# A change to a kernel

A Trainium2 kernel in raw Bass. Each change is traced through the code before it is run; then its result is given, and at the end why.

## The inputs

From the reference program:

~~~python
D_MODEL = 1024
BATCH = 1
SEQ = 256
DEPTH = 2
GRID_W = 64
CTX_LEN = 256
EPS = 1e-6
ROPE_THETA = 10000.0
Q_BLOCK = 128
FOURIER_WIDTH = D_MODEL // 4
FOURIER_GROUPS = 4
FOURIER_GROUP_DIM = FOURIER_WIDTH // FOURIER_GROUPS
DIFF_WIDTH = D_MODEL - FOURIER_WIDTH
DIFF_HEAD_DIM = 64
DIFF_V_DIM = 2 * DIFF_HEAD_DIM
DIFF_HEADS = DIFF_WIDTH // DIFF_V_DIM
IN_WIDTH_EVEN = 3 * DIFF_WIDTH + FOURIER_WIDTH
ATTN_SCALE = DIFF_HEAD_DIM ** -0.5
LAMBDA_STD = 0.1
CONV_WIDTH = 31
D_FF = -(-8 * D_MODEL // (3 * 256)) * 256
HEAD_DIM = 64
CONV_CH = 256
CONV_WIDTH_2 = 3
HGRN_HEADS = 4
HGRN_DK = 64
HGRN_DV = 64
HGRN_QK = HGRN_HEADS * HGRN_DK
HGRN_WIDTH = HGRN_HEADS * HGRN_DV
CHUNK = 64
FOX_HEADS = 8
FOX_WIDTH = FOX_HEADS * HEAD_DIM
MIX_WIDTH = CONV_CH + HGRN_WIDTH + FOX_WIDTH
MIX_IN_SIZES = (CONV_CH, CONV_CH, CONV_CH,
                HGRN_QK, HGRN_QK, HGRN_WIDTH, HGRN_WIDTH,
                FOX_WIDTH, FOX_WIDTH, FOX_WIDTH, FOX_HEADS)
D_FF_2 = 2816
def setup_inputs(seed=0):
    out = dict(first_inputs(seed))
    for name, value in second_inputs(seed + 1).items():
        if name != "x":
            out[name + "_2"] = value
    return out
def setup_inputs(seed=0):
    import zlib
    import numpy as np
    out = dict(_drawn_inputs(seed))
    spreads = {}
    factors = {'ev_lambda_q2': 8.0,
     'od_pw1_b': 6.774,
     'od_dw_b': 3.988,
     'od_ln_b': 5.133,
     'od_pw2_b': 3.319,
     'ffn1_norm_2': 3.728,
     'hgrn_out_gain_2': 7.802,
     'fox_q_gain_2': 8.0,
     'fox_k_gain_2': 8.0,
     'ffn2_norm_2': 5.632}
    for name, (base, spread) in spreads.items():
        noise = np.random.default_rng([zlib.crc32(name.encode()), seed]).standard_normal(out[name].shape)
        drawn = base * np.exp(spread * noise) if base else spread * noise
        out[name] = __import__('jax').numpy.asarray(drawn.astype(out[name].dtype))
    for name, factor in factors.items():
        out[name] = (out[name] * factor).astype(out[name].dtype)
    return out
~~~

## The kernel

This version passes the check below. Parts that the changes do not touch are left out, as marked.

~~~python
from contextlib import ExitStack
import numpy as np
import concourse.bass as bass
from concourse import mybir
F32 = mybir.dt.float32
F32R = mybir.dt.float32r
U8 = mybir.dt.uint8
ALU = mybir.AluOpType
ACT = mybir.ActivationFunctionType
AX = mybir.AxisListType
P = 128
D = 1024
KD = D // P
T = 2
S = T * P
FF = 2816
KF = FF // P
NC = KF // 2
HALF = 256
CH = 2 * HALF
SLAB = 2048
RING = 4
EPS = 1e-6
GRID_W, ROPE_THETA, HD = 64, 10000.0, 64
DW, FW = 768, 256
VD = 128
HEADS1 = DW // VD
LAMBDA_INIT = 0.8 - 0.6
TAPS = 31
FOX_H, HG_H = 8, 4
MIX_IN = 3336
# ... lines 32 to 38 stand in the diff
    "ln_rows": "ln_centred ln_mean ln_normed ln_rstd ln_var",
    "hg_gates": "hg_abs hg_1e hg_lf hg_b hg_q2t hg_k2t",
    "hg_levels": "hg_dec hg_tail hg_q hg_q1 hg_q2",
    "hg_heads": "hg_sum hg_var hg_rstd hg_og hg_normed hg_gated",
    "fox_gates": "fox_abs fox_1e fox_logf fox_bias fox_c",
    "fox_scales": "fox_sum fox_var fox_rstd fox_normed",
    "fox_statistics": "fox_s fox_max fox_inv",
    "modulations": "mods modc",
# ... lines 47 to 53 stand in the diff
    "fox_squares": "fox_sq fox_std",
    "ln_squares": "ln_silu ln_sq ln_std",
}
SEMAPHORE = {mark: sem for sem, marks in SHARED.items() for mark in marks.split()}
class Counts:
    def __init__(self, nc, ctx, known):
        self.nc, self.ctx, self.known = nc, ctx, known
        self.sems, self.n, self.table = {}, {}, {}
    def sem(self, name):
        name = SEMAPHORE.get(name, name)
        if name not in self.sems:
            self.sems[name] = self.ctx.enter_context(self.nc.semaphore(name))
        return self.sems[name]
    def up(self, name, key=0, step=1):
        assert (name, key) not in self.table, (name, key)
        shared = SEMAPHORE.get(name, name)
        self.n[shared] = self.n.get(shared, 0) + step
        self.table[name, key] = self.n[shared]
        return self.sem(name), step
    def at(self, name, key=0):
        return self.sem(name), 1 if self.known is None else self.known[name, key]
def row_tiles(w):
    return w.rearrange("(k p) n -> p k n", p=P)
def weight_slabs(A):
    slabs, first, dense = [], {}, []
    def add(parts, split=True):
        slabs.append((len(dense) if split else None, parts))
        if split:
            dense.append(len(slabs) - 1)
    def up_slab(wa, ca, wb, cb, half):
        va, vb = row_tiles(wa), row_tiles(wb)
        ks = slice(4 * half, 4 * half + 4)
        def parts(slot):
# ... lines 87 to 126 stand in the diff
    for mod in (2, 3, 4, 5):
        for s in range(4):
            ada(1, mod, s)
    down("down2", A["od_pw2_w"][0, :, :])
    chunks("up2", NC, A["ffn_w1"][1, :, :], 0, A["ffn_w3"][1, :, :], 0)
    down("down3", A["ffn_w2"][1, :, :])
    p = 3
    for l in range(2):
        for kind in ("ffn1", "mix", "ffn2"):
# ... lines 136 to 142 stand in the diff
                w = A[f"{kind}_w_in_2"][l, :, :]
                chunks(f"up{p}", NC, w, 0, w, FF)
                p += 1
                down(f"down{p}", A[f"{kind}_w_out_2"][l, :, :])
    return slabs, first, dense
COLS5 = [(0, HALF), (512, 2304), (768, 1024), (1280, 1536), (1792, 2048)]
DOWN0 = (3, 0, 1, 2)
# ... lines 150 to 152 left out
DOWNS = [(4, 0), (NC, 1), (4, 0), (NC, 1), (NC, None), (4, None), (NC, None), (NC, None), (4, None), (NC, None)]
SHIFTED = {0: (0, 2), 1: (1, 0), 2: (1, 2)}
# ... lines 155 to 166 left out
def program(nc, A, out, known):
    ctx = ExitStack()
    with ctx:
        counts = Counts(nc, ctx, known)
        up, at = counts.up, counts.at
        used_bytes = [-(-nc.sbuf_base // 32) * 32]
        def tile_at(name, shape, offset, dt=F32):
            return nc.alloc_sbuf_tensor_at(name, list(shape), dt, offset=offset)
        def place(name, shape, dt=F32, bytes_=4):
# ... lines 176 to 179 left out
        raw = [place(f"raw{r}", [P, SLAB]) for r in range(RING)]
        hi = [place(f"hi{r}", [P, SLAB], F32R) for r in range(RING)]
        lo = [place(f"lo{r}", [P, SLAB], F32R) for r in range(RING)]
        X = place("X", [P, T, D])
# ... lines 184 to 187 left out
        XN = place("XN", [P, T, D])
# ... lines 189 to 196 left out
        COLS = place("COLS", [P, A["cols"].shape[1]])
        CS = place("CS", [P, KD, 32])
        MODS = place("MODS", [P, 2, 4, KD])
        MODC = place("MODC", [P, 2, KD])
# ... lines 201 to 205 left out
        ST = place("ST", [P, 64])
        SUM = place("SUM", [P, P + 2])
        SUBG = place("SUBG", [P, 8])
        LAM = place("LAM", [P, 8])
        SS = place("SS", [P, T, 8])
        assert used_bytes[0] <= nc.sbuf_usable_end, used_bytes[0]
        bank = [ctx.enter_context(nc.psum_tensor(f"bank{b}", [P, 512], F32)) for b in range(8)]
        acc = [[bank[4 + 2 * t + n] for n in range(2)] for t in range(T)]
        tok = [slice(t * P, (t + 1) * P) for t in range(T)]
        ROW = tile_at("ROW", [P, D], gate_at + 8192)
# ... lines 216 to 227 left out
        CX = tile_at("CX", [P, T, D], ht_at + 36864)
        QT = tile_at("QT", [P, HEADS1, S], ht_at + 36864)
        ROPE = tile_at("ROPE", [P, T, 2, 32], ht_at + 43008)
        LQ = tile_at("LQ", [P, 4, HD], ht_at + 43520)
        KT = [tile_at(f"KT{i}", [P, 2, 2 * S], (gate_at + 4096, tmp_at + 12288, row_at)[i]) for i in range(3)]
# ... lines 233 to 241 left out
        DWW = tile_at("DWW", [P, KD, 32], ht_at + 37888)
# ... lines 243 to 246 left out
        UM = tile_at("UM", [P, T, MIX_IN - FOX_H], ht_at)
# ... lines 248 to 261 left out
        CU = tile_at("CU", [P, T, HALF], gate_at + 4096)
        CUT = tile_at("CUT", [P, 2, S + 4], gate_at + 6144)
        CBT = tile_at("CBT", [P, 2, S], gate_at + 8256)
# ... lines 265 to 279 left out
        def col(name, n=KD):
            return COLS[:, vec[name]:vec[name] + n]
        slabs, first, dense = weight_slabs(A)
        quarter_at = {g: key[1:] for key, g in first.items() if key[0] == "ada"}
        o_cx, o_cb, o_cc, o_hq, o_hf, o_hv, o_hg, o_fq, o_fk, o_fv = 0, 256, 512, 768, 1024, 1280, 1536, 1792, 2304, 2816
        def tensor_engine(pe):
# ... lines 286 to 293 left out
            def half_chunk(d, half, groups, signal=True):
                r = ready(d)
                for k in range(4):
                    kk = 4 * half + k
                    wh, wl = hi[r][:, k * CH:(k + 1) * CH], lo[r][:, k * CH:(k + 1) * CH]
# ... lines 299 to 302 left out
                return last
            def ada_slab(l, mod, s, b):
# ... lines 305 to 323 stand in the diff
                pe.matmul(b[:, :], SUM[0:99, 0:P], ROW[0:99, h * 512:(h + 1) * 512], start=True,
                          stop=True).then_inc(*up("gate_sum", (l, mod, h)))
# ... lines 326 to 334 left out
            for s in range(4):
                ada_slab(0, 0, s, bank[s // 2])
            pe.wait_ge(*at("small_in", 1))
            pe.wait_ge(*at("xn_in", (0, 1)))
            columns_of("x_turned", XN, (4, 5, 6, 7), KD)
# ... lines 340 to 348 stand in the diff
                for h in range(2):
                    for t in range(T):
                        last = pe.transpose(b[:, h * S + t * P:h * S + (t + 1) * P], src[:, t, o + h * P:o + (h + 1) * P],
# ... lines 352 to 354 left out
            N = len(units)
            scored = ((4, 5), (0, 1))
            def diff_scores(u):
                h, t = units[u]
                if u >= 2:
                    pe.wait_ge(*at("diff_exp", (u - 2, 1)))
                for c in range(2):
                    cs = slice(c * HD, (c + 1) * HD)
                    last = pe.matmul(bank[scored[u % 2][c]][:, :], QT[cs, h, tok[t]], KT[h // 2][cs, h % 2, :], start=True,
                                     stop=True)
                last.then_inc(*up("diff_scored", u))
# ... lines 366 to 397 left out
            for c in (2, 3, 4):
# ... lines 399 to 404 left out
                else:
                    pe.wait_ge(*at("row", (0, c - 1, 1)))
# ... lines 407 to 430 left out
                pe.wait_ge(*at("row", (0, c, 0)))
# ... lines 432 to 482 left out
            def turn_pair(i, b):
                pe.wait_ge(*at("diff_normed", i))
# ... lines 485 to 488 left out
                last.then_inc(*up("o_turned", i))
            for u in range(N):
# ... lines 491 to 503 stand in the diff
                    pe.wait_ge(*at("o_full", 3))
                    turn_pair(0, bank[7])
# ... lines 506 to 508 left out
            diff_values(N - 1)
            def turn(p, t):
                rows = XN if p in SHIFTED else X
                if p in SHIFTED:
                    pe.wait_ge(*at("normed", (p, t)))
# ... lines 514 to 523 left out
            def down(p, xh, xl, late, order=None, before=None):
                nslab, d = DOWNS[p][0], first[f"down{p}"]
                order = order or range(nslab)
# ... lines 527 to 776 left out
            def fox(l):
                units = [(h, t) for h in range(FOX_H) for t in range(T)]
                N = len(units)
# ... lines 780 to 837 left out
            def conv3(l):
                yield
                for n in range(2):
# ... lines 841 to 845 left out
                    for k in range(2):
                        for t in range(T):
                            src = CU[:, t, k * P:(k + 1) * P] if n == 0 else UM[:, t, o_cb + k * P:o_cb + (k + 1) * P]
# ... lines 849 to 901 left out
        def scalar_engine(act):
            def split(d):
                if d >= len(dense):
                    return
                g, r = dense[d], d % RING
                act.wait_ge(*at(f"landed{g % RING}", (g, 1)))
                if d >= RING:
                    act.wait_ge(*at("used", d - RING))
                act.activation(hi[r][:, :], raw[g % RING][:, :], ACT.Copy).then_inc(*up("hi", d))
            def ada_row(l, mod, h, b):
                if h == 0 and (l, mod) != (0, 0):
# ... lines 913 to 915 left out
                    else:
                        act.wait_ge(*at("ada_turned", before))
                act.wait_ge(*at("ada_used", (l, mod, 2 * h + 1)))
                act.activation(ROW[0:98, h * CH:(h + 1) * CH], b[0:98, :], ACT.Copy).then_inc(*up("row", (l, mod, h)))
            def gate_bias(l, mod):
                act.dma_start(ROW[98:99, :], A["ada_b"][l:l + 1, mod * D:(mod + 1) * D]).then_inc(*up("bias", (l, mod), 16))
# ... lines 922 to 924 left out
            def high(name, i, dst, src, made):
                act.wait_ge(*made)
                act.activation(dst, src, ACT.Copy).then_inc(*up(name, i))
            act.dma_start(COLS[:, :], A["cols"]).then_inc(*up("cols_in", 0, 16))
# ... lines 929 to 935 stand in the diff
            junk = FULL[:, 0:4, :].rearrange("p k s -> p (k s)")
            def squares(n, src, loaded):
                act.wait_ge(*at(loaded))
# ... lines 939 to 950 stand in the diff
                if i % 2 == 0:
# ... lines 952 to 957 stand in the diff
            act.wait_ge(*at("ada_turned", (0, 1)))
            gate_bias(0, 2)
            d = first["w_in"]
            def from_x(c):
                a, b2 = COLS5[c]
                b = bank[2] if c == 1 else bank[0]
                act.wait_ge(*(at("used", d + 2 * c + 1) if c < 2 else at("x_pass", c)))
                if c == 1:
                    act.activation(UROW[:, 0, a:a + HALF], b[:, 0:HALF], ACT.Copy)
                    last = act.activation(UROW[:, 0, b2:b2 + HALF], b[:, HALF:CH], ACT.Copy)
                else:
                    last = act.activation(UROW[:, 0, a:a + CH], b[:, :], ACT.Copy)
                last.then_inc(*up("uc_act", (c, "x")))
            def from_ctx(c):
                o = COLS5[c][0] - DW
                act.wait_ge(*at("used", d + 2 * c + 1))
                act.activation(CROW[:, 0, o:o + CH], bank[2][:, :], ACT.Copy).then_inc(*up("uc_act", (c, "c")))
            def heads(n, b):
                i = (n - 3) // 2
                dst, scale = (QT[:, 2 * n:2 * n + 2, :], HD ** -0.5) if n < 3 else                     (KT[i][:, :, S:2 * S], 1.0) if n % 2 else (KT[i][:, :, 0:S], 1.0)
                act.wait_ge(*at("heads_turned", n))
                act.activation(dst, b[:, :].rearrange("p (h s) -> p h s", h=2), ACT.Copy,
                               scale=scale).then_inc(*up("heads_act", n))
            from_x(0)
# ... lines 982 to 985 left out
            act.wait_ge(*at("c_turned", 3))
            act.dma_start(ROPE[:, :, :, :], A["rope"]).then_inc(*up("rope_in", 0, 16))
# ... lines 988 to 1023 stand in the diff
            def diff_softmax(u):
                j = u % 2
                st = ST[:, 8 * j:8 * j + 8]
                act.wait_ge(*at("diff_max", (u, 1)))
                if u >= 2:
                    act.wait_ge(*at("diff_turned", u - 2))
                for c, pb in ((0, P0[j]), (1, P1[j])):
                    act.activation(pb[:, :], bank[scored[j][c]][:, :], ACT.Exp, bias=st[:, c:c + 1],
                                   accum_out=st[:, 4 + c:5 + c]).then_inc(*up("diff_exp", (u, c)))
# ... lines 1033 to 1039 left out
            def diff_values(u):
                h, t = units[u]
                act.wait_ge(*at("diff_out", u))
                if u >= 1:
                    act.wait_ge(*at("diff_sq", u - 1))
                act.activation(OSQ[:, :], OROW[:, t, h * P:(h + 1) * P], ACT.Square,
                               accum_out=SS[:, t, h:h + 1]).then_inc(*up("diff_sq", u))
# ... lines 1047 to 1055 stand in the diff
                    act.wait_ge(*at("four_t", step))
                    act.activation(U1[:, step, :], b[:, :], ACT.Copy).then_inc(*up("four_u", step))
                elif step == 2:
                    act.wait_ge(*at("four_c"))
                    act.activation(ZT[:, :, :], b[:, :].rearrange("p (m s) -> p m s", m=2), ACT.Copy).then_inc(*up("four_z"))
            def o_high(i):
# ... lines 1062 to 1067 stand in the diff
            for g in range(4):
                o = (g % 2) * HD
                act.dma_start(WB[o:o + HD, g // 2, o:o + HD], A["ev_fourier_w"][0, g, :, :]).then_inc(*up("four_w", g, 16))
            for u in range(N):
                if u + 1 < N:
                    diff_softmax(u + 1)
                diff_turn(u)
                if 1 <= u <= 3:
# ... lines 1076 to 1087 stand in the diff
            o_high(2)
            split(d + 12)
            split(d + 13)
            def rows(p, t):
                if p != 3 and p not in SHIFTED:
                    return
                st = ST[:, 2 + t:3 + t] if p == 3 else ST[:, t:t + 1]
                act.wait_ge(*at("added", (p, t)))
                act.activation(XN[:, t, :], X[:, t, :], ACT.Square, accum_out=st).then_inc(*up("sq", (p, t)))
                act.wait_ge(*at("var", (p, t)))
                act.activation(st, st, ACT.Sqrt).then_inc(*up("std", (p, t)))
# ... lines 1099 to 1102 left out
            def down(p, late):
                nslab, d = DOWNS[p][0], first[f"down{p}"]
                for s in range(nslab - 3):
                    if late is not None and s == 0:
                        late()
                    split(d + s + RING)
                rows(p, 0)
                if p < 9:
                    turn(p, 0)
                split(d + nslab - 3 + RING)
                split(d + nslab - 2 + RING)
                rows(p, 1)
            def first_chunk(p):
# ... lines 1116 to 1118 left out
                if p not in SHIFTED:
                    for t in range(T):
                        act.activation(XN[:, t, :], X[:, t, :], ACT.Square,
                                       accum_out=ST[:, t:t + 1]).then_inc(*up("sq2", (p, t)))
                    act.wait_ge(*at("var2", p))
                    act.activation(ST[:, 0:T], ST[:, 0:T], ACT.Sqrt).then_inc(*up("std2", p))
                split(d + RING)
            def ffn(p):
# ... lines 1127 to 1139 left out
                for c in range(NC):
                    if c == 0:
                        first_chunk(p)
                        if p not in SHIFTED:
                            act.wait_ge(*at("rstd2", p))
# ... lines 1145 to 1152 left out
                    for t in range(T):
                        act.activation(SG[:, t, :], bank[2 * (c % 2) + t][:, 0:HALF], ACT.Silu,
                                       scale=1.0 if p in SHIFTED else ST[:, t:t + 1]).then_inc(*up("gated_ffn", (f, c, t)))
                    split(d + 2 * c + 1 + RING)
                if p == 2:
                    act.wait_ge(*at("added", (p, 1)))
                    act.dma_start(GATE[:, 0, :], A["final_g"].partition_broadcast(P)).then_inc(*up("final_in", 0, 16))
# ... lines 1160 to 1198 left out
            def build(i):
                if i < len(TAP_GROUPS):
                    if i >= 4:
                        act.wait_ge(*at("tapped", (i - 4, len(TAP_GROUPS[i - 4]) - 1)))
                    for n, (k, j) in enumerate(TAP_GROUPS[i]):
                        act.activation(DIAG[i % 4][:, n, :], IDENT[:, :], ACT.Identity,
                                       scale=DWW[:, k, j:j + 1]).then_inc(*up("diag", (i, n)))
# ... lines 1206 to 1209 left out
            for i, taps in enumerate(TAP_GROUPS):
                jobs(2)
                for n, (k, j) in enumerate(taps):
                    if j == TAPS - 1:
                        act.wait_ge(*at("tapped", (i, n)))
                        act.activation(CV[:, k, :], bank[k % 4][:, 0:S], ACT.Identity,
                                       bias=col("od_dw_b")[:, k:k + 1]).then_inc(*up("conv_act", k))
# ... lines 1217 to 1227 left out
            for t in range(T):
                act.wait_ge(*at("ln_normed", t))
                for k in range(KD):
                    last = act.activation(FULL[:, k, tok[t]], CV[:, k, tok[t]], ACT.Silu, scale=col("od_ln_g")[:, k:k + 1],
                                          bias=col("od_ln_b")[:, k:k + 1])
# ... lines 1233 to 1297 left out
            def fox(l):
                N = FOX_H * T
# ... lines 1300 to 1336 left out
            def conv3(l):
                yield
                for n in range(2):
                    act.wait_ge(*at("c3_rows", (l, n)))
                    act.wait_ge(*at("c3_pad"))
                    dst = (CUT[:, :, 2:2 + S], CBT[:, :, :])[n]
# ... lines 1343 to 1346 left out
            def mix(p):
                l, d = MIXES[p], first[f"up{p}"]
                jobs = background([fox_decay(l), hgrn_decay(l)])
                for c in range(6):
                    if c == 0:
                        first_chunk(p)
                        act.wait_ge(*at("rstd2", p))
# ... lines 1354 to 1357 left out
                    act.activation(UM[:, 0, c * CH:(c + 1) * CH], bank[2 * (c % 2)][:, :], ACT.Identity,
                                   scale=ST[:, 0:1]).then_inc(*up("um_act", (l, c)))
# ... lines 1360 to 1366 left out
                act.activation(UM[:, 0, 6 * CH:6 * CH + HALF], bank[0][:, 0:HALF], ACT.Identity,
                               scale=ST[:, 0:1]).then_inc(*up("um_act", (l, 6)))
# ... lines 1369 to 1376 left out
            for l in range(2):
                if l == 0:
                    act.wait_ge(*at("lb_diff"))
                    act.activation(LB[:, 3:5, :], LB[:, 1:3, :], ACT.Exp).then_inc(*up("lb_exp"))
# ... lines 1381 to 1383 left out
        def vector_engine(dve):
            def split(d):
                if d >= len(dense):
                    return
                g, r = dense[d], d % RING
                dve.wait_ge(*at(f"landed{g % RING}", (g, 1)))
                if d >= RING:
                    dve.wait_ge(*at("used", d - RING))
                dve.wait_ge(*at("hi", d))
                dve.tensor_tensor(lo[r][:, :], raw[g % RING][:, :], hi[r][:, :].bitcast(F32), ALU.subtract).then_inc(*up("lo", d))
            def ada_mods(l, mod, b):
                n = (0, 1, None, 2, 3)[mod]
                sums = b[:, 0:2 * KD].rearrange("p (k c) -> p k c", c=2)
                o = vec[f"ada_b{l}"] + mod * KD
                bias = COLS[:, o:o + KD]
                dve.wait_ge(*at("ada_turned", (l, mod)))
                if l == 0 and n < 2:
                    dve.tensor_tensor(MODC[:, n, :], sums[:, :, 1], bias, ALU.add).then_inc(*up("modc", (n, 0)))
                dve.tensor_tensor(MODS[:, l, n, :], sums[:, :, 0], bias, ALU.add).then_inc(*up("mods", (l, n, 0)))
                if n % 2:
                    gain = col(f"mix{l}" if n == 1 else f"ffn{l}")
# ... lines 1405 to 1414 stand in the diff
            def columns_of(name, banks, n, gains, shifts, h, l, k0=0, key=lambda i: i, between=None):
                for i in range(n // 2):
                    b = bank[banks[i % len(banks)]]
                    dve.wait_ge(*at(f"{name}_turned", key(i)))
                    for k in (2 * i, 2 * i + 1):
                        src = b[:, (k % 2) * S:(k % 2 + 1) * S]
                        if shifts is not None:
                            m = dve.tensor_scalar(FULL[:, k, :], src, gains[:, k:k + 1], shifts[:, k:k + 1], ALU.mult, ALU.add)
                        else:
                            m = dve.tensor_copy(FULL[:, k, :], src)
                        m.then_inc(*up(f"{name}_full", key(k)))
                    if between is not None:
# ... lines 1427 to 1449 stand in the diff
                b = bank[3] if c == 1 else bank[1]
                dve.wait_ge(*(at("used", d + 2 * c + 1) if c < 2 else at("x_pass", c)))
                if c == 1:
                    dve.tensor_copy(UROW[:, 1, a:a + HALF], b[:, 0:HALF])
                    last = dve.tensor_copy(UROW[:, 1, b2:b2 + HALF], b[:, HALF:CH])
                else:
                    last = dve.tensor_copy(UROW[:, 1, a:a + CH], b[:, :])
                last.then_inc(*up("uc_dve", (c, "x")))
            def from_ctx(c):
                o = COLS5[c][0] - DW
                dve.wait_ge(*at("used", d + 2 * c + 1))
                dve.tensor_copy(CROW[:, 1, o:o + CH], bank[3][:, :]).then_inc(*up("uc_dve", (c, "c")))
            def rotate(c, cc):
                part = UROW[:, :, cc:cc + HALF].rearrange("p t (h x d) -> p t h x d", h=4, x=2)
                x1, x2 = part[:, :, :, 0, :], part[:, :, :, 1, :]
                cos = ROPE[:, :, 0:1, :].broadcast_to([P, T, 4, 32])
                sin = ROPE[:, :, 1:2, :].broadcast_to([P, T, 4, 32])
                dve.wait_ge(*at("uc_act", (c, "x")))
                dve.wait_ge(*at("uc_dve", (c, "x")))
                if cc:
                    dve.wait_ge(*at("roped", cc - HALF))
                else:
                    dve.wait_ge(*at("rope_in"))
                for dst, u, v in ((TURNED[0], x1, cos), (TURNED[1], x2, sin), (TURNED[2], x1, sin), (TURNED[3], x2, cos)):
                    last = dve.tensor_tensor(dst[:, :, :, :], u, v, ALU.mult)
                last.then_inc(*up("rope_part", cc))
# ... lines 1476 to 1481 stand in the diff
            dve.wait_ge(*at("modc", (1, 1)))
            dve.wait_ge(*at("x_lo", 3))
            columns_of("c", (4, 5, 6, 7), KD, MODC[:, 1, :], MODC[:, 0, :], CTXh, CTXl)
# ... lines 1485 to 1518 stand in the diff
            def diff_softmax(u):
                j = u % 2
                st = ST[:, 8 * j:8 * j + 8]
                dve.wait_ge(*at("diff_scored", u))
                for c in range(2):
                    dve.tensor_reduce(st[:, c:c + 1], bank[scored[j][c]][:, :], AX.X, ALU.max,
                                      negate=True).then_inc(*up("diff_max", (u, c)))
            def diff_combine(u):
                j = u % 2
                st = ST[:, 8 * j:8 * j + 8]
# ... lines 1529 to 1531 left out
                dve.reciprocal(st[:, 6:8], st[:, 4:6]).then_inc(*up("diff_inv", u))
                dve.wait_ge(*at("diff_inv", u))
                dve.tensor_scalar(st[:, 2:3], st[:, 7:8], st[:, 4:5], LAM[:, 4:5], ALU.mult, ALU.mult).then_inc(*up("diff_rel", u))
                dve.wait_ge(*at("diff_rel", u))
                dve.scalar_tensor_tensor(out=P0[j][:, :], in0=P1[j][:, :], scalar=st[:, 2:3], in1=P0[j][:, :], op0=ALU.mult,
                                         op1=ALU.add).then_inc(*up("diff_mixed", u))
            def diff_values(u):
                h, t = units[u]
                dve.wait_ge(*at("diff_valued", u))
                dve.tensor_scalar(OROW[:, t, h * P:(h + 1) * P], bank[3][:, 0:P], ST[:, 8 * (u % 2) + 6:8 * (u % 2) + 7], None,
# ... lines 1542 to 1547 stand in the diff
            def pair_full(i, b):
                if i:
                    dve.wait_ge(*at("o_lo", i - 1))
                dve.wait_ge(*at("o_turned", i))
                dve.tensor_scalar(OT[:, 0:2, :], b[:, :].rearrange("p (k s) -> p k s", k=2), SUBG[:, 0:1], None,
                                  ALU.mult).then_inc(*up("o_full", i))
            def o_low(i):
                k = 2 if i == 3 else 0
                ks = slice(2 * i, 2 * i + 2)
# ... lines 1557 to 1569 stand in the diff
                    dve.wait_ge(*at("four_g"))
                    dve.tensor_copy(OT[:, 2:4, :], bank[7][:, :].rearrange("p (m s) -> p m s", m=2)).then_inc(*up("o_full", 3))
                    pair_norm(0)
                if u == 7:
                    o_low(3)
                    pair_full(0, bank[7])
# ... lines 1576 to 1583 stand in the diff
            o_low(2)
            split(d + 12)
            split(d + 13)
            def residual(p, t):
# ... lines 1588 to 1590 left out
                else:
                    dve.wait_ge(*at("used", first[f"down{p}"] + DOWNS[p][0] - 1))
                for n in range(2):
                    cols = slice(n * 512, n * 512 + 512)
                    src = acc[t][n][:, :]
                    if gate is None:
                        half = 0.5 if DOWNS[p][0] == NC else 1.0
                        last = dve.scalar_tensor_tensor(out=X[:, t, cols], in0=src, scalar=half, in1=X[:, t, cols],
                                                        op0=ALU.mult, op1=ALU.add)
                    else:
                        if p == 2:
                            dve.tensor_tensor(XN[:, t, cols], src, B2[:, cols], ALU.add).then_inc(*up("down_bias", (t, n)))
                            dve.wait_ge(*at("down_bias", (t, n)))
                            src = XN[:, t, cols]
# ... lines 1605 to 1610 left out
            def rows(p, t):
# ... lines 1612 to 1614 left out
                st = ST[:, 2 + t:3 + t] if p == 3 else ST[:, t:t + 1]
                dve.wait_ge(*at("sq", (p, t)))
                dve.tensor_scalar(st, st, 1.0 / D, EPS, ALU.mult, ALU.add).then_inc(*up("var", (p, t)))
                dve.wait_ge(*at("std", (p, t)))
                dve.reciprocal(st, st).then_inc(*up("rstd", (p, t)))
                dve.wait_ge(*at("rstd", (p, t)))
# ... lines 1621 to 1623 left out
                else:
                    dve.tensor_scalar(XN[:, t, :], X[:, t, :], st, None, ALU.mult).then_inc(*up("normed", (p, t)))
# ... lines 1626 to 1644 left out
            def down(p, late):
                nslab, d = DOWNS[p][0], first[f"down{p}"]
                for s in range(nslab - 3):
                    if late is not None and s == 0:
                        late()
                    split(d + s + RING)
                rows(p, 0)
                if p < 9:
                    turn(p, 0)
                split(d + nslab - 3 + RING)
                split(d + nslab - 2 + RING)
                rows(p, 1)
# ... lines 1657 to 1662 left out
                    dve.tensor_scalar(ST[:, 0:T], ST[:, 0:T], 1.0 / D, EPS, ALU.mult, ALU.add).then_inc(*up("var2", p))
# ... lines 1664 to 1666 left out
            def ffn(p, during=None):
                f, d = FFNS[p], first[f"up{p}"]
                def turn_chunk(c, b):
                    src = b[:, :].rearrange("p (k s) -> p k s", k=2)
# ... lines 1671 to 1859 left out
            def hgrn(l):
# ... lines 1861 to 1917 left out
                st = ST[:, 8:16]
# ... lines 1919 to 1935 left out
            def fox(l):
                units = [(h, t) for h in range(FOX_H) for t in range(T)]
                N = len(units)
# ... lines 1939 to 2107 left out
def constants():
# ... lines 2109 to 2120 left out
    scale = 1.0 / np.sqrt(S * HD)
# ... lines 2122 to 2132 left out
    row = np.repeat(np.arange(rows, dtype=np.float32), GRID_W)
    colm = np.tile(np.arange(GRID_W, dtype=np.float32), rows)
    half = HD // 2
# ... lines 2136 to 2147 left out
    parts, vec, n = [], {}, 0
    def add(name, a):
        nonlocal n
        a = np.asarray(a).reshape(-1, P)
        parts.append(a)
        vec[name] = n
        n += a.shape[0]
# ... lines 2155 to 2188 left out
~~~

## The check

Each version is built for the chip and then run in the instruction-level simulator with its race detector on. The run must end, and the outputs must be finite and agree with the reference within bounds. A version can fail by a data race, a semaphore race, a deadlock, NaN or inf, wrong values, a read of memory that it has not written, or a refusal by the build. The simulator fills memory that was never written with NaN and refuses most reads of bytes that still belong to an earlier tile.

## Change 1, to the kernel above

~~~diff
--- before.py
+++ after.py
@@ -32,7 +32,8 @@
 LEVELS = (64, 32, 16, 8, 4, 2, 1)
 SHARED = {
     "lambdas": "lam_prod lam_sum lam_a lam subg",
-    "row_scales": "var_in rstd_in var rstd var2 rstd2",
+    "row_scales": "rstd_in var rstd var2 rstd2",
+    "diff_scales": "diff_rstd diff_normed",
     "diff_statistics": "diff_max diff_inv diff_rel diff_mixed",
     "rotated": "rope_part roped",
     "bounds": "lb lb_diff lb_max",
@@ -47,7 +48,7 @@
     "down_parts": "down_bias down_gated",
     "row_squares": "sq sq2 sq_in std std2",
     "exponents": "lam_exp lb_exp",
-    "diff_squares": "diff_sq diff_log diff_rstd",
+    "diff_squares": "diff_sq diff_std",
     "hg_logs": "hg_e hg_ln hg_sig hg_z",
     "hg_squares": "hg_rows hg_sq hg_std hg_silu",
     "fox_logs": "fox_e fox_ln",
@@ -87,40 +88,59 @@
             v = slot[:, :].rearrange("p (k n) -> p k n", k=4)
             return [(v[:, :, 0:HALF], va[:, ks, ca:ca + HALF]), (v[:, :, HALF:CH], vb[:, ks, cb:cb + HALF])]
         add(parts)
-    def down(name, w, order=None):
+    def down_slab(w, s):
+        def parts(slot):
+            d = slot[:, :].rearrange("p (k n) -> p k n", k=2)
+            return [(d[:, k, :], w[(2 * s + k) * P:(2 * s + k + 1) * P, :]) for k in range(2)]
+        add(parts)
+    def down(name, w):
         first[name] = len(dense)
-        for s in order or range(w.shape[0] // (2 * P)):
-            def parts(slot, s=s):
-                d = slot[:, :].rearrange("p (k n) -> p k n", k=2)
-                return [(d[:, k, :], w[(2 * s + k) * P:(2 * s + k + 1) * P, :]) for k in range(2)]
-            add(parts)
-    def wide_slab(w, c0, split):
+        for s in range(w.shape[0] // (2 * P)):
+            down_slab(w, s)
+    def wide_slab(w, c0):
         v = row_tiles(w)
         def parts(slot):
             d = slot[:, :].rearrange("p (k n) -> p k n", k=KD)
             return [(d[:, 4 * h:4 * h + 4, :], v[:, 4 * h:4 * h + 4, c0:c0 + HALF]) for h in range(2)]
-        add(parts, split)
+        add(parts)
     def ada(l, mod, s):
         first["ada", l, mod, s] = len(slabs)
-        wide_slab(A["ada_w"][l, :, :], mod * D + s * HALF, False)
+        v, c0, k0 = row_tiles(A["ada_w"][l, :, :]), mod * D + s // 2 * CH, 4 * (s % 2)
+        def parts(slot):
+            d = slot[:, :].rearrange("p (k n) -> p k n", k=4)
+            return [(d[:, 2 * h:2 * h + 2, :], v[:, k0 + 2 * h:k0 + 2 * h + 2, c0:c0 + CH]) for h in range(2)]
+        add(parts, False)
     def chunks(name, n, wa, ca, wb, cb, width=HALF, after=None):
         first[name] = len(dense)
         for c in range(n):
             for half in range(2):
                 up_slab(wa, ca + c * width, wb, cb + c * width, half)
-            for unit in after[c] if after else ():
-                ada(*unit)
+                if after and half == 0 and c:
+                    for unit in after[c - 1]:
+                        ada(*unit)
+    def in_slab(c, half):
+        w, (a, b) = A["ev_w_in"][0, :, :], COLS5[c]
+        up_slab(w, a, w, b, half)
     for mod in range(2):
         for s in range(4):
             ada(0, mod, s)
     first["w_in"] = len(dense)
-    for c, (a, b) in enumerate(COLS5):
+    for c in range(3):
         for half in range(2):
-            up_slab(A["ev_w_in"][0, :, :], a, A["ev_w_in"][0, :, :], b, half)
-        if c >= 2:
-            for s in range(4):
-                ada(0, c, s)
-    down("down0", A["ev_w_out"][0, :, :], DOWN0)
+            in_slab(c, half)
+    w_out = A["ev_w_out"][0, :, :]
+    first["down0"] = first["w_in"] + 10
+    for c in (2, 3, 4):
+        ada(0, c, 0)
+        for half in range(2):
+            ada(0, c, 1 + half)
+            if c < 4:
+                in_slab(c + 1, half)
+            else:
+                down_slab(w_out, DOWN0[half])
+        ada(0, c, 3)
+    for s in DOWN0[2:]:
+        down_slab(w_out, s)
     chunks("up0", NC, A["ffn_w1"][0, :, :], 0, A["ffn_w3"][0, :, :], 0, after=FFN_ADA)
     down("down1", A["ffn_w2"][0, :, :])
     chunks("up1", 4, A["od_pw1_w"][0, :, :], 0, A["od_pw1_w"][0, :, :], D)
@@ -136,7 +156,7 @@
             if kind == "mix":
                 w = A["w_mix_in_2"][l, :, :]
                 chunks(f"up{p}", 6, w, 0, w, HALF, CH)
-                wide_slab(w, 3072, True)
+                wide_slab(w, 3072)
                 p += 1
                 down(f"down{p}", A["w_mix_out_2"][l, :, :])
             else:
@@ -305,19 +325,20 @@
                 g = first["ada", l, mod, s]
                 r = g % RING
                 pe.wait_ge(*at(f"landed{r}", (g, 1)))
-                w = raw[r][:, :].rearrange("p (k n) -> p k n", k=KD)
-                half = slice((s % 2) * HALF, (s % 2 + 1) * HALF)
-                for k in range(KD):
-                    o = 32 * (k % 4)
-                    last = pe.matmul(b[o:o + 32, half], CS[:, k, :], w[:, k, :], start=(k < 4), stop=(k >= 4),
-                                     tile_position=(0, o))
+                w = raw[r][:, :].rearrange("p (k n) -> p k n", k=4)
+                for k in range(4):
+                    o = 32 * k
+                    last = pe.matmul(b[o:o + 32, :], CS[:, 4 * (s % 2) + k, :], w[:, k, :], start=(s % 2 == 0),
+                                     stop=(s % 2 == 1), tile_position=(0, o))
                 last.then_inc(*up("ada_used", (l, mod, s)))
-            def ada_turn(l, mod, b):
-                pe.wait_ge(*at("row", (l, mod, 1)))
-                for k in range(KD):
-                    last = pe.matmul(b[:, 2 * k:2 * k + 2], ROW[0:98, k * P:(k + 1) * P], SUM[0:98, P:P + 2], start=True,
-                                     stop=True)
-                last.then_inc(*up("ada_turned", (l, mod)))
+            def ada_turn(l, mod, b, halves=(0, 1)):
+                for h in halves:
+                    pe.wait_ge(*at("row", (l, mod, h)))
+                    for k in range(4 * h, 4 * h + 4):
+                        last = pe.matmul(b[:, 2 * k:2 * k + 2], ROW[0:98, k * P:(k + 1) * P], SUM[0:98, P:P + 2], start=True,
+                                         stop=True)
+                if halves[-1] == 1:
+                    last.then_inc(*up("ada_turned", (l, mod)))
             def ada_gate(l, mod, h, b):
                 pe.wait_ge(*at("row", (l, mod, 1)))
                 pe.wait_ge(*at("bias", (l, mod)))
@@ -340,9 +361,10 @@
             for s in range(2):
                 ada_slab(0, 1, s, bank[2])
             ada_turn(0, 0, bank[0])
-            for s in range(2, 4):
-                ada_slab(0, 1, s, bank[3])
-            ada_turn(0, 1, bank[1])
+            ada_slab(0, 1, 2, bank[3])
+            ada_turn(0, 1, bank[1], (0,))
+            ada_slab(0, 1, 3, bank[3])
+            ada_turn(0, 1, bank[1], (1,))
             def heads(n, b):
                 src, o = (UROW, n * HALF) if n < 3 else (CROW, (n - 3) // 2 * HALF) if n % 2 == 0 else \
                     (UROW, DW + (n - 3) // 2 * HALF)
@@ -491,13 +513,13 @@
                 if u == 1:
                     pe.wait_ge(*at("uc_act", (4, "c")))
                     pe.wait_ge(*at("uc_dve", (4, "c")))
+                if u + 2 < N:
+                    diff_scores(u + 2)
                 diff_turn(u)
                 if u == 0:
                     ada_turn(0, 4, bank[7])
                 if u >= 1:
                     diff_values(u - 1)
-                if u + 2 < N:
-                    diff_scores(u + 2)
                 if 1 <= u <= 4:
                     four(u - 1)
                 if u == 6:
@@ -929,7 +951,6 @@
             act.dma_start(SUM[:, :], A["sum"]).then_inc(*up("small_in", 0, 16))
             act.dma_start(IDENT[:, :], A["ident"]).then_inc(*up("small_in", 1, 16))
             act.dma_start(X[:, :, :], A["x"][0, :, :].rearrange("(t p) d -> p t d", p=P)).then_inc(*up("x_in", 0, 16))
-            act.dma_start(CX[:, :, :], A["ctx"][0, :, :].rearrange("(t p) d -> p t d", p=P)).then_inc(*up("cx_in", 0, 16))
             act.wait_ge(*at("cols_in"))
             act.wait_ge(*at("cs_zero"))
             act.activation(CS[:, :, 0:2], col("c", 2 * KD).rearrange("p (c k) -> p k c", c=2), ACT.Silu).then_inc(*up("cs"))
@@ -939,12 +960,14 @@
                 for t in range(T):
                     o = 2 * n + t
                     act.activation(junk, src[:, t, :], ACT.Square, accum_out=ST[:, o:o + 1]).then_inc(*up("sq_in", (n, t)))
-                    act.wait_ge(*at("var_in", (n, t)))
-                    act.activation(ST[:, o:o + 1], ST[:, o:o + 1], ACT.Sqrt).then_inc(*up("std_in", (n, t)))
+                    act.wait_ge(*at("sq_in", (n, t)))
+                    act.activation(ST[:, o:o + 1], ST[:, o:o + 1], ACT.Sqrt, scale=1.0 / D,
+                                   bias=col("eps", 1)).then_inc(*up("std_in", (n, t)))
             squares(0, X, "x_in")
             for h in range(2):
                 ada_row(0, 0, h, bank[h])
-            squares(1, CX, "cx_in")
+            act.wait_ge(*at("ada_used", (0, 1, 0)))
+            act.dma_start(CX[:, :, :], A["ctx"][0, :, :].rearrange("(t p) d -> p t d", p=P)).then_inc(*up("cx_in", 0, 16))
             for h in range(2):
                 ada_row(0, 1, h, bank[2 + h])
             for i in range(4):
@@ -952,6 +975,7 @@
                     split(i // 2)
                 high("x_hi", i, XTh[:, 2 * i:2 * i + 2, :], FULL[:, 2 * i:2 * i + 2, :], at("x_full", 2 * i + 1))
             split(2)
+            squares(1, CX, "cx_in")
             split(3)
             act.dma_start(DFT[:, :, :], A["dft"]).then_inc(*up("four_in", 0, 16))
             act.dma_start(CCM[:, :, :], A["ccm"]).then_inc(*up("four_in", 1, 16))
@@ -988,36 +1012,35 @@
             for n, name in enumerate(("ev_lambda_q1", "ev_lambda_k1", "ev_lambda_q2", "ev_lambda_k2")):
                 act.dma_start(LQ[:, n, :], A[name][0, :].partition_broadcast(P)).then_inc(*up("lam_in", n, 16))
             from_x(1)
-            split(d + 6)
-            split(d + 7)
-            act.wait_ge(*at("lam_sum", 1))
-            act.activation(LAM[:, 2:4], LAM[:, 0:2], ACT.Exp).then_inc(*up("lam_exp"))
             from_x(2)
             ada_row(0, 2, 0, bank[7])
+            split(d + 6)
             for n in (0, 1):
                 heads(n, bank[4 + n])
+            split(d + 7)
             act.wait_ge(*at("c_lo", 3))
             from_ctx(2)
             ada_row(0, 2, 1, bank[7])
             heads(2, bank[6])
-            split(d + 8)
-            split(d + 9)
             from_x(3)
             ada_gate(0, 2, 0, bank[6])
             ada_gate(0, 2, 1, bank[5])
             ada_row(0, 3, 0, bank[7])
+            split(d + 8)
             heads(3, bank[4])
             heads(4, bank[5])
+            split(d + 9)
             from_ctx(3)
             ada_row(0, 3, 1, bank[7])
-            split(d + 10)
-            split(d + 11)
             heads(5, bank[4])
             heads(6, bank[5])
+            act.wait_ge(*at("lam_sum", 1))
+            act.activation(LAM[:, 2:4], LAM[:, 0:2], ACT.Exp).then_inc(*up("lam_exp"))
             from_x(4)
             ada_row(0, 4, 0, bank[7])
             heads(7, bank[4])
             heads(8, bank[5])
+            split(d + 10)
             units = [(h, t) for h in range(HEADS1) for t in range(T)]
             N = len(units)
             scored = ((4, 5), (0, 1))
@@ -1047,9 +1070,7 @@
             def pair_norm(i):
                 ss = SS[:, :, 2 * i:2 * i + 2]
                 act.wait_ge(*at("diff_sq", 4 * i + 3))
-                act.activation(ss, ss, ACT.Ln, scale=1.0 / VD, bias=col("eps", 1)).then_inc(*up("diff_log", i))
-                act.wait_ge(*at("diff_log", i))
-                act.activation(ss, ss, ACT.Exp, scale=-0.5).then_inc(*up("diff_rstd", i))
+                act.activation(ss, ss, ACT.Sqrt, scale=1.0 / VD, bias=col("eps", 1)).then_inc(*up("diff_std", i))
             def four(step):
                 b = bank[7]
                 if step < 2:
@@ -1062,6 +1083,7 @@
                 k = 2 if i == 3 else 0
                 high("o_hi", i, XTh[:, 2 * i:2 * i + 2, :], OT[:, k:k + 2, :], at("o_full", i))
             diff_softmax(0)
+            split(d + 11)
             from_ctx(4)
             ada_row(0, 4, 1, bank[7])
             act.wait_ge(*at("wb_zero"))
@@ -1076,12 +1098,14 @@
                     four(u - 1)
                 if u >= 1:
                     diff_values(u - 1)
+                if u == 6:
+                    o_high(3)
                 if u in (4, 8):
                     pair_norm(u // 4 - 1)
-                if u == 6:
-                    o_high(3)
                 if u == 8:
                     o_high(0)
+                if u == N - 1:
+                    act.activation(LAM[:, 6:7], LAM[:, 2:3], ACT.Sqrt)
             diff_values(N - 1)
             pair_norm(2)
             o_high(1)
@@ -1405,10 +1429,10 @@
                     dve.wait_ge(*at("mods", (l, n, 0)))
                     dve.scalar_tensor_tensor(out=MODS[:, l, n, :], in0=MODS[:, l, n, :], scalar=1.0, in1=gain, op0=ALU.add,
                                              op1=ALU.mult).then_inc(*up("mods", (l, n, 1)))
-                    if l == 0 and n == 1:
-                        dve.wait_ge(*at("modc", (1, 0)))
-                        dve.scalar_tensor_tensor(out=MODC[:, 1, :], in0=MODC[:, 1, :], scalar=1.0, in1=gain, op0=ALU.add,
-                                                 op1=ALU.mult).then_inc(*up("modc", (1, 1)))
+            def context_mods():
+                dve.wait_ge(*at("modc", (1, 0)))
+                dve.scalar_tensor_tensor(out=MODC[:, 1, :], in0=MODC[:, 1, :], scalar=1.0, in1=col("mix0"), op0=ALU.add,
+                                         op1=ALU.mult).then_inc(*up("modc", (1, 1)))
             def low(name, i, dst, src, h, made):
                 dve.wait_ge(*made)
                 dve.tensor_tensor(dst, src, h.bitcast(F32), ALU.subtract).then_inc(*up(name, i))
@@ -1427,23 +1451,24 @@
                         between(i)
                     ks = slice(k0 + 2 * i, k0 + 2 * i + 2)
                     low(f"{name}_lo", key(i), l[:, ks, :], FULL[:, 2 * i:2 * i + 2, :], h[:, ks, :], at(f"{name}_hi", key(i)))
-            for n, (src, dst, loaded) in enumerate(((X, XN, "x_in"), (CX, CX, "cx_in"))):
+            def normed(n, src, dst, loaded):
                 for t in range(T):
                     st = ST[:, 2 * n + t:2 * n + t + 1]
-                    dve.wait_ge(*at("sq_in", (n, t)))
-                    dve.tensor_scalar(st, st, 1.0 / D, EPS, ALU.mult, ALU.add).then_inc(*up("var_in", (n, t)))
                     dve.wait_ge(*at("std_in", (n, t)))
                     dve.reciprocal(st, st).then_inc(*up("rstd_in", (n, t)))
                     dve.wait_ge(*at(loaded))
                     dve.wait_ge(*at("rstd_in", (n, t)))
                     dve.tensor_scalar(dst[:, t, :], src[:, t, :], st, None, ALU.mult).then_inc(*up("xn_in", (n, t)))
+            normed(0, X, XN, "x_in")
             ada_mods(0, 0, bank[0])
             ada_mods(0, 1, bank[1])
             dve.wait_ge(*at("mods", (0, 1, 1)))
             columns_of("x", (4, 5, 6, 7), KD, MODS[:, 0, 1, :], MODS[:, 0, 0, :], XTh, XTl,
                        between=lambda i: split(i // 2) if i % 2 == 0 else None)
             split(2)
+            normed(1, CX, CX, "cx_in")
             split(3)
+            context_mods()
             d = first["w_in"]
             def from_x(c):
                 a, b2 = COLS5[c]
@@ -1476,6 +1501,19 @@
                 dve.wait_ge(*at("rope_part", cc))
                 dve.tensor_tensor(x1, TURNED[0][:, :, :, :], TURNED[1][:, :, :, :], ALU.subtract)
                 dve.tensor_tensor(x2, TURNED[2][:, :, :, :], TURNED[3][:, :, :, :], ALU.add).then_inc(*up("roped", cc))
+            def lambda_sums():
+                dve.wait_ge(*at("lam_in", 3))
+                for n in range(2):
+                    dve.tensor_tensor(LQ[:, 2 * n, :], LQ[:, 2 * n, :], LQ[:, 2 * n + 1, :], ALU.mult).then_inc(*up("lam_prod", n))
+                dve.wait_ge(*at("lam_prod", 1))
+                for n in range(2):
+                    dve.tensor_reduce(LAM[:, n:n + 1], LQ[:, 2 * n, :], AX.X, ALU.add).then_inc(*up("lam_sum", n))
+            def factor():
+                dve.wait_ge(*at("lam_exp"))
+                dve.tensor_scalar(LAM[:, 5:6], LAM[:, 3:4], LAMBDA_INIT, None, ALU.subtract).then_inc(*up("lam_a"))
+                dve.wait_ge(*at("lam_a"))
+                dve.tensor_tensor(LAM[:, 4:5], LAM[:, 5:6], LAM[:, 2:3], ALU.subtract).then_inc(*up("lam"))
+                dve.tensor_scalar(SUBG[:, 0:1], col("subln", 1), 1.0 - LAMBDA_INIT, None, ALU.mult).then_inc(*up("subg"))
             from_x(0)
             split(d + 4)
             split(d + 5)
@@ -1485,34 +1523,24 @@
             rotate(0, 0)
             rotate(0, 256)
             from_x(1)
+            rotate(1, 512)
+            lambda_sums()
+            from_x(2)
             split(d + 6)
+            rotate(2, 768)
             split(d + 7)
-            rotate(1, 512)
-            dve.wait_ge(*at("lam_in", 3))
-            for n in range(2):
-                dve.tensor_tensor(LQ[:, 2 * n, :], LQ[:, 2 * n, :], LQ[:, 2 * n + 1, :], ALU.mult).then_inc(*up("lam_prod", n))
-            dve.wait_ge(*at("lam_prod", 1))
-            for n in range(2):
-                dve.tensor_reduce(LAM[:, n:n + 1], LQ[:, 2 * n, :], AX.X, ALU.add).then_inc(*up("lam_sum", n))
-            from_x(2)
-            rotate(2, 768)
             rotate(2, 1024)
             dve.wait_ge(*at("c_lo", 3))
             from_ctx(2)
+            from_x(3)
             split(d + 8)
+            rotate(3, 1280)
             split(d + 9)
-            dve.wait_ge(*at("lam_exp"))
-            dve.tensor_scalar(LAM[:, 5:6], LAM[:, 3:4], LAMBDA_INIT, None, ALU.subtract).then_inc(*up("lam_a"))
-            dve.wait_ge(*at("lam_a"))
-            dve.tensor_tensor(LAM[:, 4:5], LAM[:, 5:6], LAM[:, 2:3], ALU.subtract).then_inc(*up("lam"))
-            dve.tensor_scalar(SUBG[:, 0:1], col("subln", 1), 1.0 - LAMBDA_INIT, None, ALU.mult).then_inc(*up("subg"))
-            from_x(3)
-            rotate(3, 1280)
             from_ctx(3)
+            ada_mods(0, 3, bank[6])
+            factor()
+            from_x(4)
             split(d + 10)
-            split(d + 11)
-            ada_mods(0, 3, bank[6])
-            from_x(4)
             units = [(h, t) for h in range(HEADS1) for t in range(T)]
             N = len(units)
             scored = ((4, 5), (0, 1))
@@ -1542,6 +1570,8 @@
                                   ALU.mult).then_inc(*up("diff_out", u))
             def pair_norm(i):
                 ss = SS[:, :, 2 * i:2 * i + 2]
+                dve.wait_ge(*at("diff_std", i))
+                dve.reciprocal(ss, ss).then_inc(*up("diff_rstd", i))
                 dve.wait_ge(*at("diff_rstd", i))
                 ov = OROW[:, :, 2 * i * P:(2 * i + 2) * P].rearrange("p t (h d) -> p t h d", h=2)
                 dve.tensor_tensor(ov, ov, ss.unsqueeze(3).broadcast_to([P, T, 2, VD]), ALU.mult).then_inc(*up("diff_normed", i))
@@ -1557,13 +1587,15 @@
                 low("o_lo", i, XTl[:, ks, :], OT[:, k:k + 2, :], XTh[:, ks, :], at("o_hi", i))
             dve.wait_ge(*at("lam"))
             diff_softmax(0)
+            split(d + 11)
             from_ctx(4)
+            diff_softmax(1)
             for u in range(N):
-                if u + 1 < N:
-                    diff_softmax(u + 1)
                 diff_combine(u)
                 if u == 0:
                     ada_mods(0, 4, bank[7])
+                if u + 2 < N:
+                    diff_softmax(u + 2)
                 if u >= 1:
                     diff_values(u - 1)
                 if u == 5:
@@ -1576,8 +1608,9 @@
                 if u == 9:
                     o_low(0)
                     pair_norm(1)
+                if u == N - 1:
+                    pair_full(1, bank[7])
             diff_values(N - 1)
-            pair_full(1, bank[7])
             pair_norm(2)
             o_low(1)
             pair_full(2, bank[0])
~~~

### Trace

1. The hunks in order.
   - `SHARED`: `var_in` is dropped. `diff_rstd` and `diff_normed` form `diff_scales`. `diff_std` joins `diff_sq`.
   - `weight_slabs`: `down_slab` and `in_slab` are added, ada slabs become 4 k-tiles by 512 columns, and the stream is interleaved.
   - PE: `ada_slab` accumulates over two slabs, `ada_turn` gains halves, `diff_scores(u + 2)` moves earlier.
   - ACT: the CX load and `squares(1)` move, Sqrt gets scale and bias, splits and `lam_exp` move, `pair_norm` uses Sqrt, and `LAM[:, 6:7]` is written.
   - DVE: `context_mods`, `normed`, `lambda_sums` and `factor` are moved pieces. `pair_norm` adds a reciprocal, `diff_softmax(u + 2)` moves, and `pair_full(1)` moves.

2. Shared semaphores. `diff_rstd` and `diff_normed` are both raised by DVE: 1, 2 for pair 0, then 3, 4 and 5, 6. `diff_sq` and `diff_std` are both ACT. `rstd_in` and the others in `row_scales` are DVE. Each name keeps one incrementing engine, and the waits use counts from the same program order. The Trainium skill (PSUM page) calls the ScalarE and VectorE queues strict FIFO, so no foreign increment can meet a wait.

3. Ada arithmetic. Slab s carries columns `s // 2 * CH` and k-tiles 4*(s%2) to 4*(s%2)+3.
   - For s=0, `start` is true and quadrants 0, 32, 64, 96 receive k=0..3. For s=1, k=4..7 accumulate. s=2 and 3 repeat this for columns 512..1023.
   - `CS[:, 4 * (s % 2) + k, :]` matches. Each quadrant still holds k plus k+4, so SUM over 98 rows is unchanged.
   - Each start clears its own bank and quadrant, as the Trainium skill says for PSUM. One output is 512 fp32, exactly one bank.
   - `ada_row` waits for slab 2h+1, the end of the group.

4. Can something clobber the bank between the two slabs? For (0,1), slab 2 and slab 3 go to bank 3, with `ada_turn(0, 1, bank[1], (0,))` between them, which writes bank 1. That turn needs row (0,1,0). ACT makes it after `ada_used` (0,1,1) and `ada_turned` (0,0), both already issued by PE. Bank 1 was drained by row (0,0,1), which `ada_turn(0, 0)` waits for. The interior lines for c=2..4 and the ffn callers are left out. The old halves also had to survive in one bank until `ada_row`.

5. Slab stream. Dense 0..5 are g8..13. Then:
   - c=2: ada g14, g15, dense6 g16, ada g17, dense7 g18, ada g19.
   - c=3: g20, g21, dense8 g22, g23, dense9 g24, g25.
   - c=4: g26, g27, dense10 g28, g29, dense11 g30, g31. Dense12 and 13 are g32 and g33.

   `first["down0"]` = w_in+10 agrees with dense10. The order DOWN0 = 3, 0, 1, 2 is kept.

6. Does the ring of 4 lock?
   - Split(6) needs g12 split, which is dense4, done, and used 2.
   - Split(7) needs g14 used, covered by row (0,2,0).
   - Split(8) needs g18 split and used 4.
   - Split(9) needs g20 used and g19 used, covered by rows (0,3,0) and (0,2,1).
   - Split(10) needs g24 split and, in queue order, g23, which is ada (0,3,2), covered by row (0,3,1).
   - Split(11) needs g26 used, covered by row (0,4,0), and used 7.

   On both engines `from_x(3)` comes after splits 6 and 7, and `from_x(4)` after 8 and 9. No cycle is visible.

7. `after[c - 1]` is emitted inside chunk c, so `after[NC - 1]` would never be emitted. FFN_ADA is in left-out lines, so whether its last entry is empty cannot be read. The delayed slab sits one dense slab later than before, and splits run RING ahead, so the ring itself is no obstacle.

8. Late `squares(1)` writes junk into `FULL[:, 0:4, :]`, after x has used FULL. Can it hit DVE's `x_lo` reads? ACT has passed `at("x_full", 7)` in the last `high`. DVE raises that after `x_lo` 0, 1 and 2 in its strict FIFO. `x_lo` 3 reads FULL 6:8, outside 0:4. On the other side, the c columns write FULL only after `c` is turned from the normalised CX, and `normed(1)` waits `std_in`. Ordered both ways.

9. Sqrt in place: ACT waits its own `sq_in`, then computes sqrt(sum/D + eps). COLS was awaited by `cols_in`. DVE waits `std_in`, takes the reciprocal, waits `rstd_in` and multiplies. The CX load is awaited by both engines, and CX precedes QT, ROPE and LQ in the shared bytes as before. `context_mods` waits `modc` (1,0), and the c columns still wait (1,1).

10. Attention pipeline. At u=0 PE issues scores(2) after `diff_exp` (0,1), into banks 4 and 5. That exp follows `diff_max` (0,1), so both readers are finished. DVE softmax(2) writes only ST columns 0:2 of slot 0. ACT exp(0) has read them, since `diff_scored` 2 follows it. ACT exp(2) overwrites columns 4:6 after `diff_max` 2, which DVE raises after combine(0), and P0/P1 after `diff_turned` 0. At u=5, scores(7) needs exp(5), made in ACT trip 4. The last score, 11, is issued at u=9, with DVE softmax(11) in the same trip.

11. Cycle check on pairs. DVE u=5 `pair_norm(0)` needs `diff_std` 0 from ACT u=4. PE u=6 turns pair 0. DVE u=7 fills it, ACT u=8 makes `o_hi` 0, and DVE u=9 runs `o_low(0)` and `pair_norm(1)`, whose `diff_std` 1 comes from ACT u=8. `pair_full(1)` at u=11 waits `o_lo` 0 and `o_turned` 1. The hidden call lies in PE's loop or before `diff_values(N - 1)`, neither of which needs DVE's last values.

12. Lambda: `lam_exp` follows `lam_sum`. `factor` waits it before `lam`, and softmax waits `lam`. The dummy Sqrt reads LAM 2, a positive exp written long before and ordered through DVE's `lam` and `diff_max`. Column 6 has no printed reader.

13. Forecast. The riskiest visible access is junk over FULL, closed by `at("x_full", 2 * i + 1)` at i=3. The residual doubt is the hidden FFN_ADA tail and the hidden PE order. The version should pass.

Verdict before the run: it passes the check (chance of passing: 80 in 100).

### Result

The version failed with a data race.

~~~text
PsumBankConflict: PSUM bank conflict (core 0): PE WRITE(bank7) and the earlier Activation READ(bank7) both use PSUM bank 7, partitions 0-31, and nothing orders them: the earlier instruction is Activation instruction #75 and engine PE is only synchronized with Activation instructions through #73.
Prior Instruction I-9411 : ACT Activation wait:S[ada_used]>=20 out=[dt.float32@ROW_81_set+512:[[1024, 98], [1, 512]]] in=[dt.float32@bank7_set:[[512, 98], [1, 512]], 0, 1, 0] func=ActivationFunctionType.Copy  update:S[row]++1
Current Instruction I-847 :  PE Matmult wait:S[row]>=9 out=[dt.float32@bank7_set:[[512, 128], [1, 2]]] in=[dt.float32@SUM_77_set+128:[[130, 98], [1, 2]], dt.float32@ROW_81_set:[[1024, 98], [1, 128]]] start_tensor_calc=True stop_tensor_calc=True tile_size=(128, 128) tile_position=(0, 0) 
~~~

## Trying a fix

The message sets a PE matmul on bank 7, released by `row` >= 9, against an earlier ACT copy of bank 7 into ROW from column 512, which waited for `ada_used` >= 20. Each modulation raises `ada_used` four times and `row` twice, so ACT's 20 is slab (0,4,3) and its copy is `ada_row(0, 4, 1, bank[7])`, the tenth `row`. PE's 9 is row (0,4,0): the first half of `ada_turn(0, 4, bank[7])`. The change replaced one wait for row (l, mod, 1) by a wait per half, so PE writes bank 7 before its second half has been copied out. Disjoint columns would not help. The repair must wait for the last requested row before the first matmul. Doing so inside `ada_turn` covers every caller, likely the left-out ones too, and keeps the split turn of (0,1), which writes bank 1 while its rows come from banks 2 and 3.

~~~diff
--- before.py
+++ after.py
@@ -333,6 +333,6 @@
                 last.then_inc(*up("ada_used", (l, mod, s)))
             def ada_turn(l, mod, b, halves=(0, 1)):
+                pe.wait_ge(*at("row", (l, mod, halves[-1])))
                 for h in halves:
-                    pe.wait_ge(*at("row", (l, mod, h)))
                     for k in range(4 * h, 4 * h + 4):
                         last = pe.matmul(b[:, 2 * k:2 * k + 2], ROW[0:98, k * P:(k + 1) * P], SUM[0:98, P:P + 2], start=True,
~~~

With `halves[-1]` equal to 1, PE waits for `row` 10 before it touches bank 7, so both ACT copies are complete; the split calls keep their own rows. No count changes. The wait cannot close a new cycle, since the same call already needed that row before its second half, and ACT makes it before its attention loop. What remains is a second fault behind this one, in the left-out feed-forward calls or the tail of FFN_ADA. Chance of passing: 84 in 100.

The patched version passed the check.

The pass confirms that the one moved wait closes the bank 7 race and exposes no deadlock or second fault; the patched version was not run on a chip. The patch cures the fault and keeps the split turn of (0,1). It gives up at least one harmless overlap: `ada_turn(0, 0, bank[0])` now holds its first half for a row copied from bank 1. The turn of (0,3) stands in left-out lines; its rows come from bank 7 and `ada_mods(0, 3, bank[6])` reads its result from bank 6, so it may lose another. No other printed place needs mending.

## Why change 1 failed

By the Trainium skill (PSUM page), a TensorE write and a ScalarE read of one bank and quadrant at once raise `PSUM_COLLISION` and mostly spoil the read; without a same-cycle overlap, the first turn columns could still replace sums not yet copied. Before the change, the opening `pe.wait_ge(*at("row", (l, mod, 1)))` guarded the bank as well as the data in `ROW`.

The trace in hindsight. Step 4 stopped short. It asked about clobbering only for `ada_turn(0, 1, bank[1], (0,))`, where ACT still has to read bank 3 and the turn writes bank 1. It never ran the default `halves=(0, 1)` through the rewritten loop, although step 1 listed that `ada_turn` gains halves and the call with `bank[7]` is printed in the u=0 trip.

No other printed wait covers the read, and the message, which has PE synchronized with ACT only through #73, rules out one in the left-out body of `diff_turn`. PE's `uc_act` (4, "c") wait stands under `if u == 1:`, after the turn. Both `from_ctx(4)`, which raises it, and the `diff_exp` (0,1) that step 10 found awaited in scores(2) precede `ada_row(0, 4, 1, bank[7])` in ACT's queue.

Step 3 checked that `ada_row` waits for its slabs but not who waits for `ada_row` before writing the bank. Step 13 put the risk in junk over `FULL` and the doubt in left-out lines, while the race can be read from printed ones; the patched version passed with both as they were. The ring positions of steps 5 and 6 and the `diff_scales` counts of step 2 recount correctly.

To carry over. When one wait for the last part is split into a wait per part, check every caller whose output bank is also the source that the later part still reads, since the old single wait guarded that bank as well as the data.
